# A change to a kernel

A Trainium2 kernel in Tile. Each change is traced through the code before it is run; then its result is given, and at the end why.

## The inputs

From the reference program:

~~~python
D_MODEL = 1024
BATCH = 1
SEQ = 1024
DEPTH = 2
N_MIXERS = 2
N_HEADS = 8
QK_HEAD_DIM = 128
V_HEAD_DIM = 128
KV_RANK = 256
IDX_HEADS = 8
IDX_HEAD_DIM = 64
TOPK_MAX = 256
Q_BLOCK = 128
A_IN = N_HEADS * QK_HEAD_DIM + KV_RANK + IDX_HEADS * IDX_HEAD_DIM + IDX_HEAD_DIM + IDX_HEADS
GMLP_HALF = 2 * D_MODEL
GMLP_GROUPS = 8
GMLP_GROUP_DIM = GMLP_HALF // GMLP_GROUPS
CHUNK = 128
D_FF = -(-8 * D_MODEL // (3 * 256)) * 256
N_MOD = 6
EPS = 1e-6
N_A = (DEPTH + 1) // 2
N_B = DEPTH // 2
kernel_name = 'hybrid_dsa_gmlp_swiglu_adaln'
_drawn_inputs = setup_inputs
def setup_inputs(seed: int = 0) -> dict:
    key = jax.random.key(seed)
    ks = jax.random.split(key, 24)
    f32 = jnp.float32
    nrm = lambda k, shape, s: jax.random.normal(k, shape, f32) * s
    D = D_MODEL
    return {
        'x': nrm(ks[0], (BATCH, SEQ, D), 1.0),
        'c': nrm(ks[1], (BATCH, D), 1.0),
        'mod_w': nrm(ks[2], (DEPTH, D, N_MOD * D), 0.5 * D ** -0.5),
        'mod_b': nrm(ks[3], (DEPTH, N_MOD * D), 0.02),
        'norm_mix_g': 1.0 + nrm(ks[4], (DEPTH, D), 0.02),
        'norm_ffn_g': 1.0 + nrm(ks[5], (DEPTH, D), 0.02),
        'a_w_in': nrm(ks[6], (N_A, D, A_IN), D ** -0.5),
        'a_g_kv': 1.0 + nrm(ks[7], (N_A, KV_RANK), 0.02),
        'a_g_kidx': 1.0 + nrm(ks[8], (N_A, IDX_HEAD_DIM), 0.02),
        'a_b_kidx': nrm(ks[9], (N_A, IDX_HEAD_DIM), 0.02),
        'a_w_uk': nrm(ks[10], (N_A, N_HEADS, QK_HEAD_DIM, KV_RANK), QK_HEAD_DIM ** -0.5),
        'a_w_uv': nrm(ks[11], (N_A, N_HEADS, KV_RANK, V_HEAD_DIM), KV_RANK ** -0.5),
        'a_w_o': nrm(ks[12], (N_A, N_HEADS * V_HEAD_DIM, D), (N_HEADS * V_HEAD_DIM) ** -0.5),
        'b_w_in': nrm(ks[13], (N_B, D, 2 * GMLP_HALF), D ** -0.5),
        'b_ln_g': 1.0 + nrm(ks[14], (N_B, GMLP_HALF), 0.02),
        'b_ln_b': nrm(ks[15], (N_B, GMLP_HALF), 0.02),
        'b_w_s': nrm(ks[16], (N_B, GMLP_GROUPS, CHUNK, CHUNK), 0.5 * CHUNK ** -0.5),
        'b_b_s': 1.0 + nrm(ks[17], (N_B, GMLP_GROUPS, CHUNK), 0.1),
        'b_w_out': nrm(ks[18], (N_B, GMLP_HALF, D), GMLP_HALF ** -0.5),
        'ffn_w_gate': nrm(ks[19], (DEPTH, D, D_FF), D ** -0.5),
        'ffn_w_up': nrm(ks[20], (DEPTH, D, D_FF), D ** -0.5),
        'ffn_w_down': nrm(ks[21], (DEPTH, D_FF, D), D_FF ** -0.5),
        'final_g': 1.0 + nrm(ks[22], (D,), 0.02),
    }
def setup_inputs(seed=0):
    import zlib
    import numpy as np
    out = dict(_drawn_inputs(seed))
    spreads = {}
    factors = {'norm_mix_g': 6.774,
     'norm_ffn_g': 6.822,
     'a_g_kv': 8.0,
     'a_g_kidx': 8.0,
     'a_b_kidx': 8.0,
     'b_ln_g': 47.854,
     'b_ln_b': 47.556,
     'final_g': 8.227,
     'b_b_s': 3.395}
    for name, (base, spread) in spreads.items():
        noise = np.random.default_rng([zlib.crc32(name.encode()), seed]).standard_normal(out[name].shape)
        drawn = base * np.exp(spread * noise) if base else spread * noise
        out[name] = __import__('jax').numpy.asarray(drawn.astype(out[name].dtype))
    for name, factor in factors.items():
        out[name] = (out[name] * factor).astype(out[name].dtype)
    return out
~~~

## The kernel

This version passes the check below.

~~~python
from contextlib import ExitStack
import concourse.bass as bass
import concourse.tile as tile
from concourse import mybir
from concourse.masks import make_identity
from concourse._compat import with_exitstack
F32 = mybir.dt.float32
F32R = mybir.dt.float32r
BF16 = mybir.dt.bfloat16
I32 = mybir.dt.int32
I16 = mybir.dt.int16
AF = mybir.ActivationFunctionType
ALU = mybir.AluOpType
PSUM = bass.MemoryType.PSUM
DRAM = bass.MemoryType.DRAM
P = 128
D = 1024
T = 1024
KT = 8
CW = 512
NH = 8
NB = 8
TOPK = 256
FT = 22
GE = 16
EPS = 1e-6
NEG = -3.0e38
ATT_SCALE = 128 ** -0.5
IDX_SCALE = (8 ** -0.5) * (64 ** -0.5)
VSTEP = (1, 2)
V_MODB, V_NMIX, V_NFFN, V_FIN, V_GKV, V_LNG, V_LNB, V_N = 0, 96, 112, 128, 136, 138, 154, 170
@with_exitstack
def trunk(ctx, tc, xT, c, modT, vec, kgb, w_idx, w_a, wuk, wuv, wo, wg, wu, wd,
          bwu, bwv, bwo, bws, bbs, outT):
    nc = tc.nc
    PE, DVE, ACT, POOL, SP = nc.tensor, nc.vector, nc.scalar, nc.gpsimd, nc.sync
    cst = ctx.enter_context(tc.tile_pool(name="cst", bufs=1))
    pg = ctx.enter_context(tc.tile_pool(name="pg", bufs=37))
    wrp = ctx.enter_context(tc.tile_pool(name="wrp", bufs=2))
    wsp = ctx.enter_context(tc.tile_pool(name="wsp", bufs=8))
    tmp = ctx.enter_context(tc.tile_pool(name="tmp", bufs=4))
    sm = ctx.enter_context(tc.tile_pool(name="sm", bufs=4))
    psa = ctx.enter_context(tc.tile_pool(name="psa", bufs=4, space=PSUM))
    psb = ctx.enter_context(tc.tile_pool(name="psb", bufs=4, space=PSUM))
    drm = ctx.enter_context(tc.tile_pool(name="drm", bufs=1, space=DRAM))
    def page(name, dt=F32):
        return pg.tile([P, 1024], dt, name=name, tag="pg")
    def t2(name, dt=F32):
        return tmp.tile([P, CW], dt, name=name, tag="t2")
    def pa(name):
        return psa.tile([P, CW], F32, name=name, tag="pa")
    def pb(name):
        return psb.tile([P, CW], F32, name=name, tag="pb")
    def hl(name):
        t = pg.tile([P, 2, CW], F32R, name=name, tag="pg")
        return t[:, 0, :], t[:, 1, :]
    def f(ap):
        return ap.bitcast(F32)
    def split_w(src, n, name, pool=None, eng=None, rpool=None):
        pl_, tag = pool or (wsp, "ws")
        rp, rtag = rpool or (wrp, "wr")
        r = rp.tile([P, 1024], F32, name=name + "r", tag=rtag)
        SP.dma_start(r[:, :n], src)
        h = pl_.tile([P, 1024], F32R, name=name + "h", tag=tag)
        l = pl_.tile([P, 1024], F32R, name=name + "l", tag=tag)
        ACT.copy(h[:, :n], r[:, :n])
        (eng or DVE).tensor_sub(l[:, :n], r[:, :n], f(h[:, :n]))
        return h, l
    def kslices(hl, n, w=P):
        h, l = hl
        return [(h[:, k * w:(k + 1) * w], l[:, k * w:(k + 1) * w]) for k in range(n)]
    def mm3(ps, st, mv, first, last):
        sh, sl = st
        mh, ml = mv
        PE.matmul(ps, sh, mh, start=first, stop=False)
        PE.matmul(ps, sh, ml, start=False, stop=False)
        PE.matmul(ps, sl, mh, start=False, stop=last)
    def acc_mm(ps, sts, mvs):
        n = len(sts)
        for i in range(n):
            mm3(ps, sts[i], mvs[i], i == 0, i == n - 1)
    def evac(ps, hi, lo):
        ACT.copy(hi, ps)
        DVE.tensor_sub(lo, ps, f(hi))
    ident = cst.tile([P, P], F32, name="ident")
    make_identity(nc, ident)
    ones = cst.tile([P, P], F32, name="ones")
    DVE.memset(ones, 1.0)
    V = cst.tile([P, V_N], F32, name="V")
    SP.dma_start(V, vec)
    cb = page("cb")
    SP.dma_start(cb, c.to_broadcast([P, D]))
    cact = page("cact")
    ACT.activation(cact, cb, AF.Silu)
    modv = [cst.tile([P, 48], F32, name=f"modv{l}") for l in range(2)]
    asc = [[cst.tile([P, KT], F32, name=f"asc{l}{s}") for s in range(2)] for l in range(2)]
    def mod_dot(l, j, m=None):
        if m is None:
            m = wrp.tile([P, 1024], F32, name="md", tag="wr")
        SP.dma_start(m, modT[l, j])
        dot = sm.tile([P, 1], F32, name="dot")
        DVE.scalar_tensor_tensor(m, m, 1.0, cact, op0=ALU.mult, op1=ALU.mult, accum_out=dot)
        DVE.tensor_add(modv[l][:, j:j + 1], dot, V[:, V_MODB + 48 * l + j:V_MODB + 48 * l + j + 1])
    def mod_a(l, s, k):
        gcol = (V_NFFN if s else V_NMIX) + 8 * l + k
        j = 24 * s + 8 + k
        DVE.scalar_tensor_tensor(asc[l][s][:, k:k + 1], modv[l][:, j:j + 1], 1.0, V[:, gcol:gcol + 1],
                                 op0=ALU.add, op1=ALU.mult)
    def rsqrt_small(v, n):
        s = sm.tile([P, 8], F32, name="rs_s")
        ACT.activation(s[:, :n], v, AF.Sqrt)
        y0 = sm.tile([P, 8], F32, name="rs_y0")
        DVE.reciprocal(y0[:, :n], s[:, :n])
        t = sm.tile([P, 8], F32, name="rs_t")
        DVE.tensor_mul(t[:, :n], y0[:, :n], y0[:, :n])
        DVE.scalar_tensor_tensor(t[:, :n], t[:, :n], -0.5, v, op0=ALU.mult, op1=ALU.mult)
        y = sm.tile([P, 8], F32, name="rs_y")
        DVE.scalar_tensor_tensor(y[:, :n], t[:, :n], 1.5, y0[:, :n], op0=ALU.add, op1=ALU.mult)
        return y
    def rstd_bcast(xs, n_feat, acc=None, sqs=None):
        st = pb("st")
        if acc is None:
            acc = tmp.tile([P, CW], F32, name="acc", tag="acc", bufs=1)
        for k, x in enumerate(xs):
            if k == 0:
                ACT.activation(acc, x, AF.Square)
            else:
                sq = sqs[k] if sqs else t2("sq")
                ACT.activation(sq, x, AF.Square)
                DVE.tensor_add(acc, acc, sq)
        v = sm.tile([P, 8], F32, name="var")
        for b in range(4):
            PE.matmul(st[:, b:b + 1], acc[:, b * P:(b + 1) * P], ones[:, 0:1], start=True, stop=True)
        DVE.tensor_scalar(v[:, :4], st[:, :4], 1.0 / n_feat, EPS, op0=ALU.mult, op1=ALU.add)
        y = rsqrt_small(v[:, :4], 4)
        dg = t2("dg")
        DVE.tensor_mul(dg.rearrange("p (b t) -> p b t", b=4), ident[:, None, :].to_broadcast([P, 4, P]),
                       y[:, :4, None].to_broadcast([P, 4, P]))
        rb = pb("rb")
        PE.matmul(rb, ones, dg, start=True, stop=True)
        return rb
    def norm_k(x, rb, a, sh, k):
        xr = t2("xr")
        DVE.tensor_mul(xr, x, rb)
        h = t2("hf")
        ACT.activation(h, xr, AF.Identity, scale=a[:, k:k + 1], bias=sh[:, k:k + 1])
        hi, lo = hl("h")
        ACT.copy(hi, h)
        (POOL if k % 2 else DVE).tensor_sub(lo, h, f(hi))
        return hi, lo
    def norm_chunk(xp, ch, a, sh):
        cs = slice(ch * CW, ch * CW + CW)
        rb = rstd_bcast([x[:, cs] for x in xp], D)
        return [norm_k(xp[k][:, cs], rb, a, sh, k) for k in range(KT)]
    x0 = [page("x0") for _ in range(KT)]
    for ch in range(2):
        for k in range(KT):
            SP.dma_start(x0[k][:, ch * CW:(ch + 1) * CW], xT[k, :, ch * CW:(ch + 1) * CW])
    rbs = page("rbs")
    acc0 = page("acc0")
    sq0 = [page("sq0") for _ in range(KT)]
    for ch in range(2):
        cs = slice(ch * CW, ch * CW + CW)
        ACT.copy(rbs[:, cs], rstd_bcast([x[:, cs] for x in x0], D, acc0[:, cs], [t[:, cs] for t in sq0]))
    def mod_first(k):
        mod_dot(0, 8 + k, page("md"))
        mod_dot(0, k, page("md"))
        mod_a(0, 0, k)
    mod_first(0)
    wis = kslices(split_w(w_idx, 8 * 72, "wi", pool=(pg, "pg"), rpool=(pg, "pg")), KT, 72)
    wqi = [kslices(split_w(w_a[10 + i], 1024, "wqi", eng=POOL, rpool=(pg, "pg")), KT) for i in range(4)]
    h0 = [[], []]
    kwp = [psa.tile([P, CW], F32, name="kw_ps", tag="pa") for _ in range(2)]
    qip = {(0, 0): pa("qi_ps"), (1, 0): pa("qi_ps")}
    for i in range(4):
        qip[i, 1] = pb("qi_ps")
    Q0 = 256
    def q_in(hlk, ch):
        return [t[:, Q0:] for t in hlk] if ch == 0 else hlk
    for k in range(KT):
        for ch in range(2):
            cs = slice(ch * CW, ch * CW + CW)
            h0[ch].append(norm_k(x0[k][:, cs], rbs[:, cs], asc[0][0], modv[0][:, 0:8], k))
        if k + 1 < KT:
            mod_first(k + 1)
        for ch in range(2):
            mm3(kwp[ch][:72], wis[k], h0[ch][k], k == 0, k == KT - 1)
        for (i, ch), p in qip.items():
            n = CW if ch else CW - Q0
            mm3(p[:, :n], wqi[i][k], q_in(h0[ch][k], ch), k == 0, k == KT - 1)
    kw = page("kw")
    for ch in range(2):
        DVE.tensor_copy(kw[:72, ch * CW:(ch + 1) * CW], kwp[ch][:72])
    qiA = [page("qiA", F32R) for _ in range(2)]
    qiB = [page("qiB", F32R) for _ in range(4)]
    def q_slot(h, ch):
        if ch == 0:
            return qiA[h // 4][:, (h % 4) * 256:(h % 4 + 1) * 256]
        return qiB[h // 2][:, (h % 2) * CW:(h % 2 + 1) * CW]
    def q_out(i, ch, p):
        n = CW if ch else CW - Q0
        q0, q1 = q_slot(2 * i, ch), q_slot(2 * i + 1, ch)
        ACT.copy(q0[0:64], p[0:64, :n])
        DVE.tensor_sub(q0[64:128], p[0:64, :n], f(q0[0:64]))
        ACT.copy(q1[64:128], p[64:128, :n])
        DVE.tensor_sub(q1[0:64], p[64:128, :n], f(q1[64:128]))
    for (i, ch), p in qip.items():
        q_out(i, ch, p)
    for i in range(2, 4):
        p = pa("qi_ps")
        acc_mm(p[:, :CW - Q0], wqi[i], [q_in(a, 0) for a in h0[0]])
        q_out(i, 0, p)
    wc = [kslices(split_w(w_a[8 + i], 1024, "wc", eng=POOL), KT) for i in range(2)]
    knat = page("knat")
    kn = knat[:, :NB * 72].rearrange("p (b d) -> p b d", b=NB)
    for ch in range(2):
        p = pb("kn_ps")
        for b in range(4):
            PE.transpose(p[:, b * 72:(b + 1) * 72], kw[:72, (ch * 4 + b) * P:(ch * 4 + b + 1) * P], ident[:72, :72])
        DVE.tensor_copy(knat[:, ch * 288:(ch + 1) * 288], p[:, :288])
    gb = cst.tile([P, 2, 64], F32, name="gb")
    SP.dma_start(gb, kgb.to_broadcast([P, 128]).rearrange("p (a d) -> p a d", a=2))
    mv = cst.tile([P, NB, 2], F32, name="mv")
    for b in range(NB):
        st6 = sm.tile([P, 6], F32, name="st6")
        DVE.bn_stats(st6, kn[:, b, 0:64])
        DVE.bn_aggr(mv[:, b, :], st6)
    kv_ = sm.tile([P, NB], F32, name="kvar")
    DVE.tensor_scalar(kv_, mv[:, :, 1], EPS, None, op0=ALU.add)
    kr = rsqrt_small(kv_, NB)
    kdup = page("kdup")
    kd = kdup.rearrange("p (b u d) -> p b u d", b=NB, u=2)
    for b in range(NB):
        DVE.tensor_scalar(kd[:, b, 0, :], kn[:, b, 0:64], mv[:, b, 0:1], kr[:, b:b + 1],
                          op0=ALU.subtract, op1=ALU.mult)
    DVE.tensor_mul(kd[:, :, 0, :], kd[:, :, 0, :], gb[:, 0:1, :].to_broadcast([P, NB, 64]))
    DVE.tensor_add(kd[:, :, 1, :], kd[:, :, 0, :], gb[:, 1:2, :].to_broadcast([P, NB, 64]))
    DVE.tensor_copy(kd[:, :, 0, :], kd[:, :, 1, :])
    aw = cst.tile([P, NB, 8], F32, name="aw")
    sg = cst.tile([P, NB, 8], F32, name="sg")
    DVE.tensor_scalar(sg, kn[:, :, 64:72], 0.0, 2.0, op0=ALU.is_ge, op1=ALU.mult)
    DVE.tensor_scalar(sg, sg, -1.0, None, op0=ALU.add)
    DVE.scalar_tensor_tensor(aw, kn[:, :, 64:72], IDX_SCALE, sg, op0=ALU.mult, op1=ALU.mult)
    kiH, kiL = page("kiH", F32R), page("kiL", F32R)
    for ch in range(2):
        p = pb("kT_ps")
        for b in range(4):
            PE.transpose(p[:, b * P:(b + 1) * P], kdup[:, (ch * 4 + b) * P:(ch * 4 + b + 1) * P], ident)
        evac(p, kiH[:, ch * CW:(ch + 1) * CW], kiL[:, ch * CW:(ch + 1) * CW])
    ckv = [(page("ch", F32R), page("cl", F32R)) for _ in range(2)]
    def ckv_chunk(ch):
        cs = slice(ch * CW, ch * CW + CW)
        craw = page("cr").rearrange("p (a t) -> p a t", a=2)
        for i in range(2):
            p = pb("c_ps")
            acc_mm(p, wc[i], h0[ch])
            ACT.copy(craw[:, i, :], p)
        rb = rstd_bcast([craw[:, i, :] for i in range(2)], 256)
        for i in range(2):
            cr = craw[:, i, :]
            DVE.scalar_tensor_tensor(cr, cr, V[:, V_GKV + i:V_GKV + i + 1], rb, op0=ALU.mult, op1=ALU.mult)
            ACT.copy(ckv[i][0][:, cs], cr)
            POOL.tensor_sub(ckv[i][1][:, cs], cr, f(ckv[i][0][:, cs]))
    ckv_chunk(0)
    blocks = list(range(2, NB))
    ng = len(blocks)
    groups = ((0, 1), (2, 3), (4, 5))
    sc, bias = {}, {}
    p24 = page("sc")
    sc[2], sc[4] = p24[:, :384], p24[:, 384:1024]
    for qb in (3, 5):
        sc[qb] = page("sc")[:, :(qb + 1) * P]
    for qb in (6, 7):
        sc[qb] = wsp.tile([P, 1024], F32, name="scw", tag="ws")[:, :(qb + 1) * P]
    for qbs in ((3, 2, 1, 0), (5, 4), (7, 6)):
        t = pg.tile([P, 2048], BF16, name="bias", tag="pg")
        o = 0
        for qb in qbs:
            bias[qb] = t[:, o:o + (qb + 1) * P]
            o += (qb + 1) * P
    for qb in range(2):
        n = (qb + 1) * P
        POOL.memset(bias[qb], 0.0)
        dgn = bias[qb][:, qb * P:n]
        POOL.affine_select(out=dgn, in_=dgn, compare_op=ALU.is_ge, fill=NEG, base=0,
                           pattern=[[-1, P]], channel_multiplier=1)
    def idx_scores(qb):
        n = (qb + 1) * P
        s_ = sc[qb]
        for s0 in range(0, n, CW):
            w = min(CW, n - s0)
            for h in range(8):
                p = pa("lg_ps")
                c0 = (qb - 4) * P if qb >= 4 else (qb - 2) * P
                q = q_slot(h, qb // 4)[:, c0:c0 + P]
                PE.matmul(p[:, :w], q, kiH[:, s0:s0 + w], start=True, stop=False)
                PE.matmul(p[:, :w], q, kiL[:, s0:s0 + w], start=False, stop=True)
                r = p
                ACT.activation(r[:, :w], p[:, :w], AF.Relu, scale=aw[:, qb, h:h + 1])
                if h == 0:
                    DVE.tensor_scalar(s_[:, s0:s0 + w], r[:, :w], sg[:, qb, 0:1], None, op0=ALU.mult)
                else:
                    DVE.scalar_tensor_tensor(s_[:, s0:s0 + w], r[:, :w], sg[:, qb, h:h + 1], s_[:, s0:s0 + w],
                                             op0=ALU.mult, op1=ALU.add)
        dgn = s_[:, qb * P:n]
        POOL.affine_select(out=dgn, in_=dgn, compare_op=ALU.is_ge, fill=NEG, base=0,
                           pattern=[[-1, P]], channel_multiplier=1)
    er = pg.tile([P, 2, 1024], BF16, name="er", tag="pg")
    cnt = cst.tile([P, ng], F32, name="cnt")
    sgn = cst.tile([P, ng], F32, name="sgn")
    nth = cst.tile([P, ng], F32, name="nth")
    cand = cst.tile([P, ng], I32, name="cand")
    rej = cst.tile([P, ng], I32, name="rej")
    need = cst.tile([P, ng], F32, name="need")
    lim = cst.tile([P, ng], F32, name="lim")
    for i, qb in enumerate(blocks):
        POOL.memset(lim[:, i:i + 1], float(2 * TOPK - (qb + 1) * P))
    def count_ge(i, th):
        DVE.tensor_scalar(bias[blocks[i]], sc[blocks[i]], th, None, op0=ALU.is_ge, op1=ALU.add,
                          accum_out=cnt[:, i:i + 1])
    def topk_high(g):
        gs = slice(g[0], g[-1] + 1)
        for i in g:
            count_ge(i, 0.0)
        DVE.tensor_scalar(cand[:, gs], cnt[:, gs], float(TOPK), -1.0, op0=ALU.is_lt, op1=ALU.mult)
        DVE.tensor_scalar(cand[:, gs], cand[:, gs], 1 << 30, None, op0=ALU.bitwise_xor)
        for bit in range(30, 15, -1):
            DVE.tensor_scalar(nth[:, gs], f(cand[:, gs]), -0.999999, -2.0 ** -125, op0=ALU.mult, op1=ALU.add)
            for i in g:
                hw = sc[blocks[i]].bitcast(BF16).rearrange("p (n u) -> p n u", u=2)[:, :, 1]
                ACT.activation(bias[blocks[i]], hw, AF.Sign, bias=nth[:, i:i + 1], scale=1.0,
                               accum_out=sgn[:, i:i + 1])
            DVE.tensor_tensor(rej[:, gs], sgn[:, gs], lim[:, gs], op=ALU.is_lt)
            DVE.tensor_scalar(rej[:, gs], rej[:, gs], float(1 << bit), None, op0=ALU.mult)
            DVE.scalar_tensor_tensor(cand[:, gs], rej[:, gs], 1 << (bit - 1), cand[:, gs],
                                     op0=ALU.bitwise_xor, op1=ALU.bitwise_xor)
    def topk_low(g):
        gs = slice(g[0], g[-1] + 1)
        for bit in range(15, -1, -1):
            for i in g:
                count_ge(i, f(cand[:, i:i + 1]))
            DVE.tensor_scalar(rej[:, gs], cnt[:, gs], float(TOPK), float(1 << bit), op0=ALU.is_lt, op1=ALU.mult)
            DVE.scalar_tensor_tensor(cand[:, gs], rej[:, gs], (1 << bit) >> 1, cand[:, gs],
                                     op0=ALU.bitwise_xor, op1=ALU.bitwise_xor)
        for i in g:
            qb = blocks[i]
            n = (qb + 1) * P
            th = f(cand[:, i:i + 1])
            e, rk = er[:, 0, :n], er[:, 1, :n].bitcast(I16)
            DVE.tensor_scalar(bias[qb], sc[qb], th, None, op0=ALU.is_gt, op1=ALU.add, accum_out=cnt[:, i:i + 1])
            DVE.tensor_scalar(need[:, i:i + 1], cnt[:, i:i + 1], -1.0, float(TOPK), op0=ALU.mult, op1=ALU.add)
            DVE.tensor_scalar(e, sc[qb], th, None, op0=ALU.is_equal)
            DVE.tensor_tensor_scan(rk, e, e, 0.0, op0=ALU.add, op1=ALU.bypass)
            DVE.scalar_tensor_tensor(e, rk, need[:, i:i + 1], e, op0=ALU.is_le, op1=ALU.mult)
            DVE.scalar_tensor_tensor(bias[qb], bias[qb], -1.0, e, op0=ALU.add, op1=ALU.add)
            ACT.activation(bias[qb], bias[qb], AF.Copy, scale=-NEG)
    q_d = drm.tile([NH, P, T], F32, name="q_d")
    o_d = drm.tile([NH, P, CW], F32, name="o_d")
    WQ = {}
    def q_load(h):
        if h < NH:
            WQ[h] = kslices(split_w(w_a[h], 1024, "wq", eng=POOL), KT)
    def q_proj(h):
        w = WQ[h]
        q = wsp.tile([P, 1024], F32, name="qT", tag="ws")
        for ch in range(2):
            p = pb("q_ps")
            acc_mm(p, w, h0[ch])
            ACT.copy(q[:, ch * CW:(ch + 1) * CW], p)
        SP.dma_start(q_d[h], q)
        q_load(h + 1)
    mod_q = [(0, j) for j in range(16, 48)] + [(1, j) for j in range(48)]
    def filler(n=3, pages=False):
        for _ in range(n):
            if mod_q:
                mod_dot(*mod_q.pop(0), page("md") if pages else None)
    q_load(0)
    for i in groups[0]:
        idx_scores(blocks[i])
    for i in groups[2]:
        idx_scores(blocks[i])
    ckv_chunk(1)
    for h in range(0, 1):
        q_proj(h)
    for i in groups[1]:
        idx_scores(blocks[i])
    for h in range(1, 8):
        q_proj(h)
    topk_high(groups[0])
    topk_high(groups[2])
    topk_low(groups[0])
    topk_high(groups[1])
    topk_low(groups[2])
    topk_low(groups[1])
    def split_pg(src, n, name):
        r = wrp.tile([P, 1024], F32, name=name + "r", tag="wr")
        SP.dma_start(r[:, :n], src)
        h, l = hl(name)
        ACT.copy(h[:, :n], r[:, :n])
        POOL.tensor_sub(l[:, :n], r[:, :n], f(h[:, :n]))
        return h, l
    K = [[None] * NH for _ in range(2)]
    VV = [[None] * 4 for _ in range(2)]
    def prep(h, ch):
        cs = slice(ch * CW, ch * CW + CW)
        hp = h // 2
        wk = kslices(split_pg(wuk[h], 256, "wk"), 2)
        K[ch][h] = kh, kl = hl("k")
        p = pa("k_ps")
        acc_mm(p, wk, [(a[:, cs], b[:, cs]) for a, b in ckv])
        evac(p, kh, kl)
        if h % 2 == 0:
            wv = kslices(split_pg(wuv[hp], 512, "wv"), 2, 256)
            VV[ch][hp] = vh, vl = page("vh", F32R), page("vl", F32R)
            for b2 in range(2):
                p = pa("v_ps")
                for s in range(2):
                    b = 4 * ch + 2 * b2 + s
                    acc_mm(p[:, s * 256:(s + 1) * 256],
                           [(hh[:, b * P:(b + 1) * P], ll[:, b * P:(b + 1) * P]) for hh, ll in ckv], wv)
                evac(p, vh[:, b2 * CW:(b2 + 1) * CW], vl[:, b2 * CW:(b2 + 1) * CW])
        q = t2("q")
        SP.dma_start(q, q_d[h, :, cs])
        qh, ql = hl("q")
        ACT.copy(qh, q)
        POOL.tensor_sub(ql, q, f(qh))
        return qh, ql
    def scores(h, ch, q, Sp):
        qh, ql = q
        for qs in range(4):
            qb = 4 * ch + qs
            n = (qb + 1) * P
            if n > CW or qs in (0, 3):
                S = wsp.tile([P, 1024], F32, name="S", tag="ws")
                off = 0
            else:
                off = qs * (qs + 1) // 2 * P
            S_ = S[:, off:off + n]
            Sp.append(S_)
            nm = sm.tile([P, 4], F32, name="nm")
            for ci, s0 in enumerate(range(0, n, CW)):
                w_ = min(CW, n - s0)
                kh, kl = K[ci][h]
                p = pa("s_ps")
                mm3(p[:, :w_], (qh[:, qs * P:(qs + 1) * P], ql[:, qs * P:(qs + 1) * P]),
                    (kh[:, :w_], kl[:, :w_]), True, True)
                DVE.tensor_tensor_reduce(S_[:, s0:s0 + w_], p[:, :w_], bias[qb][:, s0:s0 + w_], 1.0,
                                         (nm[:, 0:1] if ci else NEG), ALU.add, ALU.max,
                                         accum_out=nm[:, ci:ci + 1])
                lastc = ci
            DVE.tensor_scalar(nm[:, 2:3], nm[:, lastc:lastc + 1], -ATT_SCALE, None, op0=ALU.mult)
            den = sm.tile([P, 2], F32, name="den")
            ACT.activation(S_, S_, AF.Exp, bias=nm[:, 2:3], scale=ATT_SCALE, accum_out=den[:, 0:1])
            DVE.reciprocal(den[:, 1:2], den[:, 0:1])
            ACT.activation(S_, S_, AF.Copy, scale=den[:, 1:2])
            yield
    oB = []
    def values(h, ch, Sp):
        nsb = 4 * (ch + 1)
        po = pa("o_ps")
        for sb in range(nsb):
            q0 = max(0, sb - 4 * ch)
            p = pb("pt_ps")
            for qs in range(q0, 4):
                PE.transpose(p[:, qs * P:(qs + 1) * P], Sp[qs][:, sb * P:(sb + 1) * P], ident)
            c0 = q0 * P
            ph, pl = hl("pT")
            ACT.copy(ph[:, c0:], p[:, c0:])
            DVE.tensor_sub(pl[:, c0:], p[:, c0:], f(ph[:, c0:]))
            vo = (sb % 4) * 256 + (h % 2) * P
            vh, vl = VV[sb // 4][h // 2]
            mm3(po[:, c0:], (vh[:, vo:vo + P], vl[:, vo:vo + P]),
                (ph[:, c0:], pl[:, c0:]), sb == 0, sb == nsb - 1)
            yield
        if ch:
            oh, ol = hl("o")
            evac(po, oh, ol)
            oB.append((oh, ol))
        else:
            o = t2("o")
            ACT.copy(o, po)
            SP.dma_start(o_d[h], o)
    units = [(h, ch) for ch in range(2) for h in range(NH)]
    qs_ = {0: prep(*units[0])}
    Sps = {}
    def steps(g, n):
        for _ in range(n):
            next(g, None)
    for u in range(len(units) + 1):
        if u + 1 < len(units):
            qs_[u + 1] = prep(*units[u + 1])
        sg_ = vg_ = None
        if u < len(units):
            Sps[u] = []
            sg_ = scores(*units[u], qs_.pop(u), Sps[u])
        if u:
            vg_ = values(*units[u - 1], Sps.pop(u - 1))
        for _ in range(5):
            if vg_ is not None:
                steps(vg_, VSTEP[units[u - 1][1]])
            if sg_ is not None:
                steps(sg_, 1)
        if vg_ is not None:
            steps(vg_, 10)
        if u < len(units) and units[u][1]:
            filler(3)
    for k in range(KT):
        mod_a(0, 1, k)
    x1 = [page("x1") for _ in range(KT)]
    def residual(ps, xk, ch, gate, src=None):
        cs = slice(ch * CW, ch * CW + CW)
        DVE.scalar_tensor_tensor(xk[:, cs], ps, gate, (xk[:, cs] if src is None else src), op0=ALU.mult, op1=ALU.add)
    h1 = [None, None]
    for ch in range(2):
        if ch == 0:
            os_ = []
            for h in range(NH):
                o = t2("o")
                SP.dma_start(o, o_d[h])
                oh, ol = hl("o")
                ACT.copy(oh, o)
                POOL.tensor_sub(ol, o, f(oh))
                os_.append((oh, ol))
        else:
            os_ = oB
        for m in range(KT):
            w = kslices(split_w(wo[m], 1024, "wo", eng=POOL), KT)
            xs = t2("xs")
            SP.dma_start(xs, xT[m, :, ch * CW:(ch + 1) * CW])
            p = pa("y_ps")
            acc_mm(p, w, os_)
            residual(p, x1[m], ch, modv[0][:, 16 + m:17 + m], xs)
        h1[ch] = norm_chunk(x1, ch, asc[0][1], modv[0][:, 24:32])
    def ffn(l, x, h, pieces, filler):
        f0 = 0
        for pi, nf in enumerate(pieces):
            act = [[None] * nf for _ in range(2)]
            def gate_up(i, ch, w):
                pgt = pa("g_ps")
                acc_mm(pgt, w[0], h[ch])
                s = t2("sil")
                ACT.activation(s, pgt, AF.Silu)
                pu = pb("u_ps")
                acc_mm(pu, w[1], h[ch])
                DVE.tensor_mul(s, s, pu)
                ah, al = hl("act")
                ACT.copy(ah, s)
                POOL.tensor_sub(al, s, f(ah))
                act[ch][i] = (ah, al)
            def load(i):
                return [kslices(split_w(src[l, f0 + i], 1024, "wgu"), KT) for src in (wg, wu)]
            skew = 2 if pi == 0 else 1
            for i0 in range(0, nf, skew):
                idx = list(range(i0, min(nf, i0 + skew)))
                ws = [load(i) for i in idx]
                for ch in range(2):
                    for i, w in zip(idx, ws):
                        gate_up(i, ch, w)
                for i in idx:
                    filler()
            last = pi == len(pieces) - 1
            for chs in ([[0], [1]] if last else [[0, 1]]):
                for m in range(KT):
                    w = kslices(split_w(wd[l, m, :, f0 * P:(f0 + nf) * P], nf * P, "wd"), nf)
                    for ch in chs:
                        p = pa("d_ps")
                        acc_mm(p, w, act[ch])
                        residual(p, x[m], ch, modv[l][:, 40 + m:41 + m])
                if last:
                    yield chs[0]
            f0 += nf
    PIECES = [6, 6, 5, 5]
    h2 = [None, None]
    for ch in ffn(0, x1, h1, PIECES, filler):
        if ch == 0:
            while mod_q:
                mod_dot(*mod_q.pop(0))
            for s in range(2):
                for k in range(KT):
                    mod_a(1, s, k)
        h2[ch] = norm_chunk(x1, ch, asc[1][0], modv[1][:, 0:8])
    z_d = drm.tile([NB, P, 2 * D], F32, name="z_d")
    st = cst.tile([P, NB, 4, 6], F32, name="zst")
    for fc in range(4):
        wv = []
        for k2 in range(4):
            w = split_w(bwv[fc, k2], 1024, "wbv", pool=(pg, "pg") if fc % 2 else None)
            wv += kslices(w, 2, 512)
        for b in range(NB):
            p = pb("z_ps")
            o = (b % 4) * P
            acc_mm(p, [(hh[:, o:o + P], ll[:, o:o + P]) for hh, ll in h2[b // 4]], wv)
            z = t2("z")
            ACT.activation(z, p, AF.Gelu)
            DVE.bn_stats(st[:, b, fc, :], z)
            SP.dma_start(z_d[b, :, fc * CW:(fc + 1) * CW], z)
    zmv = cst.tile([P, NB, 2], F32, name="zmv")
    for b in range(NB):
        DVE.bn_aggr(zmv[:, b, :], st[:, b].rearrange("p a s -> p (a s)"))
    zv = sm.tile([P, NB], F32, name="zvar")
    DVE.tensor_scalar(zv, zmv[:, :, 1], EPS, None, op0=ALU.add)
    zr_ = rsqrt_small(zv, NB)
    zr = cst.tile([P, NB], F32, name="zr")
    DVE.tensor_copy(zr, zr_)
    h3 = [None, None]
    for g in range(8):
        ws3 = pg.tile([P, 8, P], F32, name="ws3", tag="pg")
        wc = sm.tile([P, 2, P], F32R, name="wc", bufs=2)
        SP.dma_start(ws3[:, 0, :], bws[:, g * P:(g + 1) * P])
        POOL.affine_select(out=ws3[:, 0, :], in_=ws3[:, 0, :], compare_op=ALU.is_ge, fill=0.0, base=0,
                           pattern=[[1, P]], channel_multiplier=-1)
        SP.dma_start(ws3[:, 2, :], bbs[:, g * P:(g + 1) * P].to_broadcast([P, P]))
        ACT.copy(wc[:, 0, :], ws3[:, 0, :])
        DVE.tensor_sub(wc[:, 1, :], ws3[:, 0, :], f(wc[:, 0, :]))
        p = pb("rw_ps")
        PE.matmul(p[:, :P], ones, ws3[:, 0, :], start=True, stop=True)
        ACT.copy(ws3[:, 1, :], p[:, :P])
        vn = []
        for i in range(2):
            zg = page("zg")
            vh_, vl_ = page("vnh", F32R), page("vnl", F32R)
            src = z_d[i * 4:(i + 1) * 4, :, g * 256:(g + 1) * 256].rearrange("b p e -> p b e")
            SP.dma_start(zg.rearrange("p (b e) -> p b e", b=4), src)
            for b in range(4):
                DVE.tensor_scalar(zg[:, b * 256:(b + 1) * 256], zg[:, b * 256:(b + 1) * 256],
                                  zmv[:, i * 4 + b, 0:1], zr[:, i * 4 + b:i * 4 + b + 1],
                                  op0=ALU.subtract, op1=ALU.mult)
            ACT.copy(vh_, zg)
            POOL.tensor_sub(vl_, zg, f(vh_))
            vn.append((vh_, vl_))
        ys = [[None, None], [None, None]]
        for e in range(2):
            j = 2 * g + e
            b2 = ws3[:, 3 + e, :]
            DVE.scalar_tensor_tensor(b2, ws3[:, 1, :], V[:, V_LNB + j:V_LNB + j + 1], ws3[:, 2, :],
                                     op0=ALU.mult, op1=ALU.add)
            wus = kslices(split_w(bwu[j], 1024, "wbu"), KT)
            for ch in range(2):
                pu = pa("bu_ps")
                acc_mm(pu, wus, h2[ch])
                u = t2("u")
                ACT.activation(u, pu, AF.Gelu)
                pm = pb("mx_ps")
                for b in range(4):
                    o = b * 256 + e * P
                    mm3(pm[:, b * P:(b + 1) * P], (vn[ch][0][:, o:o + P], vn[ch][1][:, o:o + P]),
                        (wc[:, 0, :], wc[:, 1, :]), True, True)
                y = t2("y")
                DVE.scalar_tensor_tensor(y.rearrange("p (b t) -> p b t", b=4), pm.rearrange("p (b t) -> p b t", b=4),
                                         V[:, V_LNG + j:V_LNG + j + 1], b2[:, None, :].to_broadcast([P, 4, P]),
                                         op0=ALU.mult, op1=ALU.add)
                DVE.tensor_mul(y, y, u)
                yh, yl = hl("y")
                ACT.copy(yh, y)
                DVE.tensor_sub(yl, y, f(yh))
                ys[ch][e] = (yh, yl)
        last = g == 7
        for chs in ([[0], [1]] if last else [[0, 1]]):
            for m4 in range(2):
                w = split_w(bwo[m4, g], 1024, "wbo")
                for mi in range(4):
                    m = m4 * 4 + mi
                    wm = [(w[0][:, (mi * 2 + k) * P:(mi * 2 + k + 1) * P],
                           w[1][:, (mi * 2 + k) * P:(mi * 2 + k + 1) * P]) for k in range(2)]
                    for ch in chs:
                        p = pa("bo_ps")
                        acc_mm(p, wm, ys[ch])
                        residual(p, x1[m], ch, modv[1][:, 16 + m:17 + m])
            if last:
                h3[chs[0]] = norm_chunk(x1, chs[0], asc[1][1], modv[1][:, 24:32])
    for ch in ffn(1, x1, h3, PIECES, lambda: None):
        cs = slice(ch * CW, ch * CW + CW)
        rb = rstd_bcast([x[:, cs] for x in x1], D)
        for k in range(KT):
            o = t2("o")
            DVE.scalar_tensor_tensor(o, x1[k][:, cs], V[:, V_FIN + k:V_FIN + k + 1], rb, op0=ALU.mult, op1=ALU.mult)
            SP.dma_start(outT[k, :, cs], o)
def _layout(i):
    import numpy as np
    def ca(a):
        return np.ascontiguousarray(a)
    def wt(w, width=128):
        k, m = w.shape
        return ca(w.reshape(k // 128, 128, m // width, width).transpose(2, 1, 0, 3)).reshape(m // width, 128, -1)
    def cols(v):
        return np.reshape(v, (-1, 128)).T
    i = {k: np.asarray(v) for k, v in i.items()}
    a = {}
    a["xT"] = ca(i["x"][0].T).reshape(8, 128, 1024)
    a["c"] = ca(i["c"].reshape(1, 1024))
    a["modT"] = ca(i["mod_w"].transpose(0, 2, 1)).reshape(2, 48, 128, 1024)
    a["vec"] = ca(np.concatenate([cols(i[n]) for n in (
        "mod_b", "norm_mix_g", "norm_ffn_g", "final_g", "a_g_kv", "b_ln_g", "b_ln_b")], axis=1))
    a["kgb"] = ca(np.concatenate([i["a_g_kidx"], i["a_b_kidx"]], axis=1))
    win = i["a_w_in"][0]
    a["w_idx"] = ca(win[:, 1792:1864].reshape(8, 128, 72).transpose(1, 0, 2)).reshape(128, 576)
    a["w_a"] = wt(win[:, :1792])
    uk = i["a_w_uk"][0]
    a["wuk"] = ca(uk.transpose(0, 2, 1).reshape(8, 2, 128, 128).transpose(0, 2, 1, 3)).reshape(8, 128, 256)
    uv = i["a_w_uv"][0]
    a["wuv"] = ca(uv.reshape(4, 2, 2, 128, 128).transpose(0, 3, 2, 1, 4)).reshape(4, 128, 512)
    a["wo"] = wt(i["a_w_o"][0])
    a["wg"] = np.stack([wt(i["ffn_w_gate"][l]) for l in range(2)])
    a["wu"] = np.stack([wt(i["ffn_w_up"][l]) for l in range(2)])
    a["wd"] = np.stack([wt(i["ffn_w_down"][l]) for l in range(2)])
    bi = i["b_w_in"][0]
    a["bwu"] = wt(bi[:, :2048])
    bv = bi[:, 2048:].reshape(4, 2, 128, 4, 512)
    a["bwv"] = ca(bv.transpose(3, 0, 2, 1, 4)).reshape(4, 4, 128, 1024)
    bo = i["b_w_out"][0].reshape(8, 2, 128, 2, 4, 128)
    a["bwo"] = ca(bo.transpose(3, 0, 2, 4, 1, 5)).reshape(2, 8, 128, 1024)
    a["bws"] = ca(i["b_w_s"][0].transpose(2, 0, 1)).reshape(128, 1024)
    a["bbs"] = ca(i["b_b_s"].reshape(1, 1024))
    return a
def kernel(**inputs):
    import numpy as np
    import concourse.bacc as bacc
    from concourse.bass_utils import run_bass_kernel_spmd
    arrays = _layout(inputs)
    nc = bacc.Bacc("TRN2", target_bir_lowering=False, num_devices=1)
    args = [nc.dram_tensor(n, a.shape, mybir.dt.from_np(a.dtype), kind="ExternalInput").ap()
            for n, a in arrays.items()]
    args.append(nc.dram_tensor("outT", (8, 128, 1024), F32, kind="ExternalOutput").ap())
    with tile.TileContext(nc) as tc:
        trunk(tc, *args)
    r = run_bass_kernel_spmd(nc, [arrays], core_ids=[0])
    o = np.asarray(r.results[0]["outT"])
    return np.ascontiguousarray(o.reshape(1024, 1024).T).reshape(1, 1024, 1024)
~~~

## The check

Each version is built for the chip and then run in the instruction-level simulator with its race detector on. The run must end, and the outputs must be finite and agree with the reference within bounds. A version can fail by a data race, a semaphore race, a deadlock, NaN or inf, wrong values, a read of memory that it has not written, or a refusal by the build. The simulator fills memory that was never written with NaN and refuses most reads of bytes that still belong to an earlier tile. Tile gives a tile its slot at its first write; tiles of one tag take their slots in the order in which the code first writes them, while other ready work may be reordered; a deadlock over slots is found when the kernel is built.

## Change 1, to the kernel above

~~~diff
--- before.py
+++ after.py
@@ -28,6 +28,11 @@
 ATT_SCALE = 128 ** -0.5
 IDX_SCALE = (8 ** -0.5) * (64 ** -0.5)
 VSTEP = (1, 2)
+SKEW = 2
+G_MIX = (2, 8, 4)
+G_FFN = (4, 3, 4)
+G_OT = 6
+G_ST = 2
 V_MODB, V_NMIX, V_NFFN, V_FIN, V_GKV, V_LNG, V_LNB, V_N = 0, 96, 112, 128, 136, 138, 154, 170
 @with_exitstack
 def trunk(ctx, tc, xT, c, modT, vec, kgb, w_idx, w_a, wuk, wuv, wo, wg, wu, wd,
@@ -36,13 +41,20 @@
     PE, DVE, ACT, POOL, SP = nc.tensor, nc.vector, nc.scalar, nc.gpsimd, nc.sync
     cst = ctx.enter_context(tc.tile_pool(name="cst", bufs=1))
     pg = ctx.enter_context(tc.tile_pool(name="pg", bufs=37))
-    wrp = ctx.enter_context(tc.tile_pool(name="wrp", bufs=2))
-    wsp = ctx.enter_context(tc.tile_pool(name="wsp", bufs=8))
-    tmp = ctx.enter_context(tc.tile_pool(name="tmp", bufs=4))
     sm = ctx.enter_context(tc.tile_pool(name="sm", bufs=4))
     psa = ctx.enter_context(tc.tile_pool(name="psa", bufs=4, space=PSUM))
     psb = ctx.enter_context(tc.tile_pool(name="psb", bufs=4, space=PSUM))
     drm = ctx.enter_context(tc.tile_pool(name="drm", bufs=1, space=DRAM))
+    grp = ExitStack()
+    def group(nwr, nws, nt, tag="t2"):
+        nonlocal wrp, wsp, tmp, in_ffn
+        grp.close()
+        in_ffn = (nwr, nws, nt) == G_FFN
+        wrp = grp.enter_context(tc.tile_pool(name="wrp", bufs=nwr))
+        wsp = grp.enter_context(tc.tile_pool(name="wsp", bufs=nws))
+        tmp = grp.enter_context(tc.tile_pool(name="tmp", bufs=nt))
+    wrp = wsp = tmp = in_ffn = None
+    group(2, 8, 4)
     def page(name, dt=F32):
         return pg.tile([P, 1024], dt, name=name, tag="pg")
     def t2(name, dt=F32):
@@ -82,6 +94,8 @@
     def evac(ps, hi, lo):
         ACT.copy(hi, ps)
         DVE.tensor_sub(lo, ps, f(hi))
+    SUM_ENG = {1: POOL, 2: POOL, 5: DVE, 6: POOL, 7: POOL}
+    LO_ENG = {1: DVE, 2: DVE, 3: DVE, 4: POOL, 5: DVE, 6: DVE, 7: POOL}
     ident = cst.tile([P, P], F32, name="ident")
     make_identity(nc, ident)
     ones = cst.tile([P, P], F32, name="ones")
@@ -120,7 +134,8 @@
     def rstd_bcast(xs, n_feat, acc=None, sqs=None):
         st = pb("st")
         if acc is None:
-            acc = tmp.tile([P, CW], F32, name="acc", tag="acc", bufs=1)
+            acc = (tmp.tile([P, CW], F32, name="acc", tag="ot", bufs=G_OT) if in_ffn else
+                   tmp.tile([P, CW], F32, name="acc", tag="acc", bufs=1))
         for k, x in enumerate(xs):
             if k == 0:
                 ACT.activation(acc, x, AF.Square)
@@ -510,7 +525,167 @@
     def residual(ps, xk, ch, gate, src=None):
         cs = slice(ch * CW, ch * CW + CW)
         DVE.scalar_tensor_tensor(xk[:, cs], ps, gate, (xk[:, cs] if src is None else src), op0=ALU.mult, op1=ALU.add)
-    h1 = [None, None]
+    g_d = drm.tile([FT, P, T], F32, name="g_d")
+    def ot(name):
+        return tmp.tile([P, CW], F32, name=name, tag="ot", bufs=G_OT)
+    def mv_new():
+        return {"raw": [], **{j: [] for j in range(1, 8)}}
+    def part(raw, op, other, k, eng):
+        hi, lo = hl("mv")
+        if op is None:
+            s = raw
+        else:
+            s = tmp.tile([P, CW], F32, name="ms", tag="st", bufs=G_ST)
+            eng.tensor_tensor(s, raw, other, op=op)
+        ACT.copy(hi, s)
+        (POOL if k % 2 else DVE).tensor_sub(lo, s, f(hi))
+        return hi, lo
+    def norm_raw(x, rb, a, sh, k, h):
+        xr = t2("xr")
+        DVE.tensor_mul(xr, x, rb)
+        ACT.activation(h, xr, AF.Identity, scale=a[:, k:k + 1], bias=sh[:, k:k + 1])
+    def moving(xp, ch, a, sh, B):
+        cs = slice(ch * CW, ch * CW + CW)
+        rb = rstd_bcast([x[:, cs] for x in xp], D)
+        for k in range(4):
+            if ch == 0:
+                r = page("hA")
+                r = r[:, :CW], r[:, CW:]
+                B["raw"].append(r)
+            else:
+                r = t2("hb"), t2("hd")
+            for i in range(2):
+                norm_raw(xp[k + 4 * i][:, cs], rb, a, sh, k + 4 * i, r[i])
+            if ch == 0:
+                B[2].append(part(r[0], None, None, k, None))
+                B[4].append(part(r[1], ALU.subtract, r[0], k, POOL))
+            else:
+                a_, c_ = B["raw"][k]
+                b_, d_ = r
+                B[3].append(part(b_, ALU.subtract, d_, k, DVE))
+                B[5].append(part(d_, None, None, k + 1, None))
+                B[1].append(part(a_, ALU.add, d_, k, DVE))
+                B[6].append(part(a_, ALU.add, b_, k + 1, POOL))
+                B[7].append(part(c_, ALU.add, d_, k, DVE))
+    x_d = [drm.tile([KT, P, T], F32, name="x_d") for _ in range(2)]
+    def x_save(x, ch):
+        cs = slice(ch * CW, ch * CW + CW)
+        for k in range(KT):
+            SP.dma_start(x_d[0][k, :, cs], x[k][:, cs])
+    def ffn(l, x, B, pieces, filler):
+        H = CW
+        nst = [0]
+        def load(i):
+            r = []
+            for src in (wg, wu):
+                t = wrp.tile([P, 1024], F32, name="wgu", tag="wr")
+                SP.dma_start(t, src[l, i])
+                r += [t[:, :H], t[:, H:]]
+            return r
+        def combo(r, j, i):
+            a11, a12, a21, a22 = r
+            o = {3: (a11, None, None), 4: (a22, None, None), 5: (a11, a12, ALU.add), 2: (a21, a22, ALU.add),
+                 1: (a11, a22, ALU.add), 6: (a21, a11, ALU.subtract), 7: (a12, a22, ALU.subtract)}[j]
+            nst[0] += 1
+            if nst[0] % 3:
+                t = pg.tile([P, 2, H], F32R, name="wst", tag="pg")
+            else:
+                t = wsp.tile([P, 2, H], F32R, name="wst", tag="ws")
+            if o[1] is None:
+                s = o[0]
+            else:
+                s = tmp.tile([P, H], F32, name="wsum", tag="st", bufs=G_ST)
+                SUM_ENG[j].tensor_tensor(s, o[0], o[1], op=o[2])
+            ACT.copy(t[:, 0], s)
+            LO_ENG[j].tensor_sub(t[:, 1], s, f(t[:, 0]))
+            return [(t[:, 0, k * P:(k + 1) * P], t[:, 1, k * P:(k + 1) * P]) for k in range(4)]
+        def prod(ps, r, j, i):
+            w = combo(r, j, i)
+            for k in range(4):
+                sh, sl = w[k]
+                mh, ml = B[j][k]
+                PE.matmul(ps, sh, mh, start=k == 0, stop=False)
+                PE.matmul(ps, sh, ml, start=False, stop=False)
+                PE.matmul(ps, sl, mh, start=False, stop=k == 3)
+        def early(i, r):
+            p4, p2 = pa("p4"), pa("p2")
+            prod(p4, r, 4, i)
+            v = ot("v")
+            ACT.copy(v, p4)
+            prod(p2, r, 2, i)
+            uA = ot("uA")
+            DVE.tensor_add(uA, v, p2)
+            return uA, v, p2
+        def late(i, r, e):
+            p3 = pb("p3")
+            prod(p3, r, 3, i)
+            u = ot("u")
+            ACT.copy(u, p3)
+            p5 = pb("p5")
+            prod(p5, r, 5, i)
+            gB = ot("gB")
+            DVE.tensor_add(gB, u, p5)
+            ACT.activation(gB, gB, AF.Silu)
+            if e is None:
+                e = early(i, r)
+            uA, v, n2 = e
+            DVE.tensor_sub(u, u, n2)
+            DVE.tensor_sub(v, v, p5)
+            p1 = pb("p1")
+            prod(p1, r, 1, i)
+            DVE.tensor_add(u, u, p1)
+            DVE.tensor_add(v, v, p1)
+            p6 = pa("p6")
+            prod(p6, r, 6, i)
+            DVE.tensor_add(u, u, p6)
+            DVE.tensor_mul(u, u, gB)
+            SP.dma_start(g_d[i, :, CW:], u)
+            p7 = pb("p7")
+            prod(p7, r, 7, i)
+            DVE.tensor_add(v, v, p7)
+            ACT.activation(v, v, AF.Silu)
+            DVE.tensor_mul(v, v, uA)
+            SP.dma_start(g_d[i, :, :CW], v)
+        es = [early(i, load(i)) for i in range(SKEW)]
+        yield None
+        for i in range(FT):
+            late(i, load(i), es[i] if i < SKEW else None)
+            filler()
+        starts = [sum(pieces[:i]) for i in range(len(pieces))]
+        def get(pi, i, ch):
+            r = t2("ga")
+            SP.dma_start(r, g_d[starts[pi] + i, :, ch * CW:(ch + 1) * CW])
+            hi, lo = hl("act")
+            ACT.copy(hi, r)
+            (POOL if i % 2 else DVE).tensor_sub(lo, r, f(hi))
+            return hi, lo
+        act = {}
+        todo = [(pi, i, ch) for pi, nf in enumerate(pieces) for ch in range(2) for i in range(nf)]
+        def fetch(n):
+            for _ in range(n):
+                if todo:
+                    k = todo.pop(0)
+                    act[k] = get(*k)
+        fetch(2 * pieces[0])
+        x[:] = [page("x1") for _ in range(KT)]
+        for k in range(KT):
+            SP.dma_start(x[k], x_d[0][k])
+        for pi, nf in enumerate(pieces):
+            f0 = starts[pi]
+            last = pi == len(pieces) - 1
+            for chs in ([[0], [1]] if last else [[0, 1]]):
+                for m in range(KT):
+                    w = kslices(split_w(wd[l, m, :, f0 * P:(f0 + nf) * P], nf * P, "wd"), nf)
+                    for ch in chs:
+                        p = pa("d_ps")
+                        acc_mm(p, w, [act[pi, i, ch] for i in range(nf)])
+                        residual(p, x[m], ch, modv[l][:, 40 + m:41 + m])
+                    if not last:
+                        fetch(2)
+                if last:
+                    yield chs[0]
+    PIECES = [6, 6, 5, 5]
+    M0 = mv_new()
     for ch in range(2):
         if ch == 0:
             os_ = []
@@ -530,48 +705,15 @@
             p = pa("y_ps")
             acc_mm(p, w, os_)
             residual(p, x1[m], ch, modv[0][:, 16 + m:17 + m], xs)
-        h1[ch] = norm_chunk(x1, ch, asc[0][1], modv[0][:, 24:32])
-    def ffn(l, x, h, pieces, filler):
-        f0 = 0
-        for pi, nf in enumerate(pieces):
-            act = [[None] * nf for _ in range(2)]
-            def gate_up(i, ch, w):
-                pgt = pa("g_ps")
-                acc_mm(pgt, w[0], h[ch])
-                s = t2("sil")
-                ACT.activation(s, pgt, AF.Silu)
-                pu = pb("u_ps")
-                acc_mm(pu, w[1], h[ch])
-                DVE.tensor_mul(s, s, pu)
-                ah, al = hl("act")
-                ACT.copy(ah, s)
-                POOL.tensor_sub(al, s, f(ah))
-                act[ch][i] = (ah, al)
-            def load(i):
-                return [kslices(split_w(src[l, f0 + i], 1024, "wgu"), KT) for src in (wg, wu)]
-            skew = 2 if pi == 0 else 1
-            for i0 in range(0, nf, skew):
-                idx = list(range(i0, min(nf, i0 + skew)))
-                ws = [load(i) for i in idx]
-                for ch in range(2):
-                    for i, w in zip(idx, ws):
-                        gate_up(i, ch, w)
-                for i in idx:
-                    filler()
-            last = pi == len(pieces) - 1
-            for chs in ([[0], [1]] if last else [[0, 1]]):
-                for m in range(KT):
-                    w = kslices(split_w(wd[l, m, :, f0 * P:(f0 + nf) * P], nf * P, "wd"), nf)
-                    for ch in chs:
-                        p = pa("d_ps")
-                        acc_mm(p, w, act[ch])
-                        residual(p, x[m], ch, modv[l][:, 40 + m:41 + m])
-                if last:
-                    yield chs[0]
-            f0 += nf
-    PIECES = [6, 6, 5, 5]
+        if ch == 0:
+            group(*G_FFN)
+        else:
+            F0 = ffn(0, x1, M0, PIECES, filler)
+            next(F0)
+        moving(x1, ch, asc[0][1], modv[0][:, 24:32], M0)
+        x_save(x1, ch)
     h2 = [None, None]
-    for ch in ffn(0, x1, h1, PIECES, filler):
+    for ch in F0:
         if ch == 0:
             while mod_q:
                 mod_dot(*mod_q.pop(0))
@@ -579,6 +721,7 @@
                 for k in range(KT):
                     mod_a(1, s, k)
         h2[ch] = norm_chunk(x1, ch, asc[1][0], modv[1][:, 0:8])
+    group(*G_MIX)
     z_d = drm.tile([NB, P, 2 * D], F32, name="z_d")
     st = cst.tile([P, NB, 4, 6], F32, name="zst")
     for fc in range(4):
@@ -602,7 +745,7 @@
     zr_ = rsqrt_small(zv, NB)
     zr = cst.tile([P, NB], F32, name="zr")
     DVE.tensor_copy(zr, zr_)
-    h3 = [None, None]
+    M1 = mv_new()
     for g in range(8):
         ws3 = pg.tile([P, 8, P], F32, name="ws3", tag="pg")
         wc = sm.tile([P, 2, P], F32R, name="wc", bufs=2)
@@ -667,14 +810,21 @@
                         acc_mm(p, wm, ys[ch])
                         residual(p, x1[m], ch, modv[1][:, 16 + m:17 + m])
             if last:
-                h3[chs[0]] = norm_chunk(x1, chs[0], asc[1][1], modv[1][:, 24:32])
-    for ch in ffn(1, x1, h3, PIECES, lambda: None):
+                if chs[0] == 0:
+                    group(*G_FFN)
+                else:
+                    F1 = ffn(1, x1, M1, PIECES, lambda: None)
+                    next(F1)
+                moving(x1, chs[0], asc[1][1], modv[1][:, 24:32], M1)
+                x_save(x1, chs[0])
+    for ch in F1:
         cs = slice(ch * CW, ch * CW + CW)
         rb = rstd_bcast([x[:, cs] for x in x1], D)
         for k in range(KT):
             o = t2("o")
             DVE.scalar_tensor_tensor(o, x1[k][:, cs], V[:, V_FIN + k:V_FIN + k + 1], rb, op0=ALU.mult, op1=ALU.mult)
             SP.dma_start(outT[k, :, cs], o)
+    grp.close()
 def _layout(i):
     import numpy as np
     def ca(a):
~~~

### Trace

1. Hunks in order.
 - Constants: `G_FFN = (4, 3, 4)`, `G_MIX = (2, 8, 4)`, `G_OT = 6`, `G_ST = 2`, `SKEW = 2`.
 - `wrp`, `wsp`, `tmp` move into a reopenable `grp`.
 - Engine tables `SUM_ENG` and `LO_ENG` are added.
 - `rstd_bcast` takes `acc` from tag "ot" when `in_ffn` holds.
 - New `part`, `moving`, `x_save`, DRAM tiles `g_d` and `x_d`, and an `ffn` with seven products.
 - The layer 0 and layer 1 call sites become `moving` plus a generator started by `next`.
 - `group(*G_MIX)` is added before the mixer, and `grp.close()` at the end.

2. Algebra. `load` gives a11, a12 = gate K halves and a21, a22 = up K halves. In `moving`, a_ and c_ are chunk 0 (k 0-3 and 4-7), b_ and d_ are chunk 1. The products are M1=(a11+a22)(a+d), M2=(a21+a22)a, M3=a11(b-d), M4=a22(c-a), M5=(a11+a12)d, M6=(a21-a11)(a+b), M7=(a12-a22)(c+d). `uA` = M4+M2, which is up chunk 0. `gB` = M3+M5, gate chunk 1. `u` = M3-M2+M1+M6, up chunk 1. `v` = M4-M5+M1+M7, gate chunk 0. All four are the Strassen results. `u*gB` goes to columns 512 onward and `silu(v)*uA` to the first 512. `get` reads the same columns by ch.

3. Are operands in `B` before use? `next(F0)` runs `early(0)` and `early(1)`, which touch only `B[4]` and `B[2]`, filled by `moving` at ch 0. Products 3, 5, 1, 6, 7 run only in `late`, after `moving` at ch 1. `x[:] = ...` mutates the caller's list `x1`, so the later norms see the reloaded pages, and both halves of `x_d[0]` were saved before the generator resumed. `x_d[1]` has no access.

4. Could a live tile lose its pool at a `group` call? At ch 0 of layer 0, `os_` and `oB` are in `pg`; the `o`, `xs` and `wo` tiles have no later reader. At g=7 of layer 1, `ys` and `ws3` are in `pg`, `wc` is in `sm`, and `y` and `u` are already consumed. `split_w`, `t2`, `mod_dot` and `ot` look up the rebound names when called. After F0 ends, nothing in the old `tmp` is read.

5. SBUF bytes. Ordinary groups hold at most 8+32+8+2 = 50 KiB. G_FFN holds wr 16, ws 12, t2 8, ot 12, st 4 = 52 KiB, with no "acc" tag since `in_ffn` is true. `pg` is 151552 bytes and the group 53248. `cst`, rounded to 32: ident and ones 1024, V 704, modv 384, asc 128, gb 512, mv 64, aw and sg 512, seven small tiles 224, zst 768, zmv 64, zr 32 = 4416. `sm`: eleven small tags at 128 = 1408, plus wc 2048 = 3456. The total is 212672 against about 212,800, leaving a hundred-odd bytes. The Trainium skill's SBUF page gives roughly 208 KiB usable, so this fits, narrowly.

6. Is `pg` (37 slots) enough in `moving` at ch 1? Live beforehand: x1 8, B2 and B4 8, hA 4 = 20. Each k adds 5 and frees one hA. After k=2 the count is 20+15-3 = 32. But layer 0 also keeps `cact`, since `mod_q` still has 80-24 = 56 entries, so it is 33. At k=3, parts 3, 5, 1, 6 bring it to 37, full. Does part 7 need a 38th? Its `tensor_tensor(s, c_, d_)` writes tag "st" first and is the last reader of `hA[3]`; that page frees before `ACT.copy(hi, s)` takes a slot. The peak is 37. The wst pages of `early` depend only on B2 and B4 and drain by themselves. `x_save` needs no `pg` slot and then frees x1: 28+1 remain, leaving 8 for weights.

7. Down phase. B pages have their last readers in `late(21)`; 12 act pages and 8 x pages follow. In pi=0, 14 more by m=6 gives 34. In pi=1, 16 acts are held plus 14 by m=6, with x 8, which is 38. Does the fetch at m=6 block? Its second `hi` needs a page freed by the m=7 matmuls. Those need `wd` from wr and ws, a "pa" bank and x, and allocate no `pg` slot, so ready m=7 work is placed first and frees pages. No cycle. Last piece in layer 0: acts 10, x 8, h2 16 = 34.

8. Smaller tags. "ot": es holds v0, uA0, v1, uA1 = 4; acc makes 5 and frees; `late(0)` adds u and gB = 6. From i=2 on, four at a time. "t2": xr, hb, xr, hd = 4 for one k; the next k's third write waits for part reads that take no t2. "st": each s dies after its `lo`. "wr": a load takes 2 of 4. "ws": `wd` h and l take 2 of 3, the next l waits for matmuls of the earlier m.

9. PSUM. "pa": p4_0, p2_0, p4_1, p2_1 fill 4 banks; the p4 banks free after `ACT.copy(v, p4)`. In `late(0)`, p2_0 is last read by `tensor_sub(u, u, n2)` before p6. In a middle trip, i=10, p4, p2 and p6 fit. "pb": p3, p5, p1, p7 are four. Each product has its own bank and opens with `start=k == 0`, which by the Trainium skill's PSUM page clears the bank's bits, so no group disturbs another.

10. Legality. Pool instructions touch only SBUF: weights, `s`, `a_`, `c_`, `d_`. Every PSUM reader is ACT or DVE with one PSUM input. Float32r tiles are written by ACT copies and subtractions. The keys 3 and 4 missing from `SUM_ENG` are never looked up since `o[1] is None`.

11. Modulation order. Attention pops 24 entries, j 16 to 39, covering `mod_a(0, 1, k)` and shift 24-31. The 22 fillers of 3 cover the remaining 56, so gate columns 40-47 exist before `residual`.

12. Weighing. The split into high and low parts keeps the added and subtracted products near fp32, so cancellation error should stay small. The riskiest access is the 37th page for part 7 at k=3, closed by `eng.tensor_tensor(s, raw, other, op=op)` preceding `ACT.copy(hi, s)`. The few spare bytes and the pool reopening are the remaining doubts. The forecast is a pass.

Verdict before the run: it passes the check (chance of passing: 77 in 100).

### Result

The version passed the check.

## Why change 1 passed

A near version deadlocked:

~~~text
DeadlockException: Deadlock detected!
Tile wgu_5833 (needed by I-5834, InstDMACopy from kernel.py::574) is waiting for a slot of tag 'wr' of pool 'wrp' (bufs=2); all of that tag's slots are held by wgu_5829, wgu_5831.
Tile hd_5988 (needed by I-5994, InstActivation from kernel.py::544) is waiting for a slot of tag 't2' of pool 'tmp' (bufs=4); all of that tag's slots are held by hb_5956, hb_5987, hd_5957, xr_5992.
If the tiles on a line above must be live at the same time, raise bufs= for their tag or give some of them another tag.
  line 854, in kernel: with tile.TileContext(nc) as tc:
~~~

From that version to this one (the hunks that bear on the fault; 9 others are left out):

~~~diff
--- before.py
+++ after.py
@@ -31,5 +31,5 @@
 SKEW = 2
 G_MIX = (2, 8, 4)
-G_FFN = (2, 4, 4)
+G_FFN = (4, 3, 4)
 G_OT = 6
 G_ST = 2
@@ -617,23 +629,26 @@
             if e is None:
                 e = early(i, r)
-            p2, uA, v = e
+            uA, v, n2 = e
+            DVE.tensor_sub(u, u, n2)
             DVE.tensor_sub(v, v, p5)
             p1 = pb("p1")
             prod(p1, r, 1, i)
             DVE.tensor_add(u, u, p1)
-            prod(p2, r, 6, i, False)
-            DVE.tensor_sub(u, u, p2)
+            DVE.tensor_add(v, v, p1)
+            p6 = pa("p6")
+            prod(p6, r, 6, i)
+            DVE.tensor_add(u, u, p6)
             DVE.tensor_mul(u, u, gB)
             SP.dma_start(g_d[i, :, CW:], u)
-            prod(p1, r, 7, i, False)
-            DVE.tensor_add(v, v, p1)
+            p7 = pb("p7")
+            prod(p7, r, 7, i)
+            DVE.tensor_add(v, v, p7)
             ACT.activation(v, v, AF.Silu)
             DVE.tensor_mul(v, v, uA)
             SP.dma_start(g_d[i, :, :CW], v)
-        rs = [load(i) for i in range(SKEW)]
-        es = [early(i, rs[i]) for i in range(SKEW)]
+        es = [early(i, load(i)) for i in range(SKEW)]
         yield None
         for i in range(FT):
-            late(i, rs[i] if i < SKEW else load(i), es[i] if i < SKEW else None)
+            late(i, load(i), es[i] if i < SKEW else None)
             filler()
         starts = [sum(pieces[:i]) for i in range(len(pieces))]
~~~

The place most likely to break was the early start of two feature tiles. `early` for i=0 and 1 must finish before `moving` at ch 1 has made `B[3]`, `B[5]`, `B[1]`, `B[6]` and `B[7]`.

The near version loaded with `rs = [load(i) for i in range(SKEW)]` and gave the same tiles to `late`. That needs 4 "wr" slots against bufs=2. wgu_5829 and wgu_5831, `load(0)`'s pair, stay held until `late(0)`, which needs the ch 1 operands, so wgu_5833 waits.

The rest of the cycle is likely, since the message does not name it. The `wsum` of product 2 in `early(1)` cannot be written without that load. The `ms` tiles of `moving` share tag "st" and are first written after it, so `part` stalls. hb_5956 and hd_5957 then stay held, and hd_5988 waits.

Here `es = [early(i, load(i)) for i in range(SKEW)]` ends each load's use inside `early`, and `late(i, load(i), ...)` fetches again. `G_FFN = (4, 3, 4)` also gives four "wr" slots. Which of the two alone would suffice is not run. That first writes go in code order within a tag comes from the stated check; the message shows the held slots, and that a slot stays held until its last reader is how the message is read here.

On a chip. No chip run of this version is shown, and a pass in the simulator leaves that open.

The trace in hindsight. The forecast was right. Step 3 gave a needed part, not the whole: `next(F0)` "touch only `B[4]` and `B[2]`". Step 8 gave the "wr" count in half a line and never followed the "st" order from `wsum` to `ms`.
Step 8 is false in "the next k's third write waits": the first xr is free by then, so the third write (xr_5992) gets a slot and the fourth (hd_5988) waits.
Step 7 is false in "acts 10, x 8, h2 16 = 34": each norm follows the last read of its chunk's acts, so the peak after them is 8+16 = 24.
Step 10's list of Pool inputs leaves out `b_`, which part 6 adds on POOL; it is an SBUF tile too, so the conclusion stands.
Step 5 recounts to 212672 bytes, and step 6 to 37 pages. The pass settles the doubts over the few spare bytes, the 37th page and reopened pools for the build and simulator.

To carry over. When work is started ahead of its remaining operands, list the tiles it keeps until those operands exist, and check per tag that they fit and that a slot is left for any tile first written behind them that is needed to make the operands.
